# A change to a kernel

A Trainium2 kernel in raw Bass. Each change is traced through the code before it is run; then its result is given, and at the end why.

## The inputs

From the reference program:

~~~python
D_MODEL = 1024
BATCH = 1
SEQ = 512
DEPTH = 1
GRID_W = 64
CTX_LEN = 256
N_MOD = 6
DIFF_HEADS = 4
DIFF_DH = 64
DIFF_VD = 2 * DIFF_DH
ATTN_WIDTH = DIFF_HEADS * DIFF_VD
HY_WIDTH = D_MODEL - ATTN_WIDTH
HY_ORDER = 2
HY_DIRS = 2
HY_EMB_DIM = 33
HY_BANDS = (HY_EMB_DIM - 1) // 2
HY_FILTER_ORDER = 64
HY_DECAY_TARGET = 1e-2
HY_FAST_DECAY_PCT = 0.3
HY_SLOW_DECAY_PCT = 1.5
Q_COLS = DIFF_HEADS * 2 * DIFF_DH
K_COLS = Q_COLS
V_COLS = ATTN_WIDTH
HY_COLS = (HY_ORDER + 1) * HY_WIDTH
IN_COLS = Q_COLS + K_COLS + V_COLS + HY_COLS
MIX_WIDTH = ATTN_WIDTH + HY_WIDTH
D_FF = 2816
SHORT_CONV = 3
ROPE_BASE = 10000.0
QBLOCK = 128
EPS = 1e-6
F32 = jnp.float32
MEM_LEN = 256
MIX_WIDTH_2 = D_MODEL
HGRN_WIDTH = MIX_WIDTH_2 // 2
MLSTM_WIDTH = MIX_WIDTH_2 - HGRN_WIDTH
HGRN_HEADS = 4
HGRN_HEAD_DIM = HGRN_WIDTH // HGRN_HEADS
MLSTM_HEADS = 4
MLSTM_HEAD_DIM = MLSTM_WIDTH // MLSTM_HEADS
CONV_WIDTH = 5
XATTN_HEADS = 4
XATTN_HEAD_DIM = D_MODEL // XATTN_HEADS
CHUNK = 64
def setup_inputs(seed=0):
    out = dict(first_inputs(seed))
    for name, value in second_inputs(seed + 1).items():
        if name != "x":
            out[name + "_2"] = value
    return out
def setup_inputs(seed=0):
    import zlib
    import numpy as np
    out = dict(_drawn_inputs(seed))
    spreads = {}
    factors = {'norm_mix': 8.0,
     'norm_ffn': 8.0,
     'lam_q1': 8.0,
     'lam_k1': 8.0,
     'lam_q2': 3.715,
     'lam_k2': 24.747,
     'subln': 8.0,
     'hy_conv_b': 8.0,
     'hy_freq': 8.0,
     'hy_norm': 8.0,
     'ffn_conv_b': 8.0,
     'norm_xattn_2': 8.0,
     'norm_mem_2': 7.825,
     'hgrn_norm_2': 2.779,
     'mlstm_conv_b_2': 8.0,
     'mlstm_norm_2': 3.15,
     'norm_mlp_2': 6.518}
    for name, (base, spread) in spreads.items():
        noise = np.random.default_rng([zlib.crc32(name.encode()), seed]).standard_normal(out[name].shape)
        drawn = base * np.exp(spread * noise) if base else spread * noise
        out[name] = __import__('jax').numpy.asarray(drawn.astype(out[name].dtype))
    for name, factor in factors.items():
        out[name] = (out[name] * factor).astype(out[name].dtype)
    return out
~~~

## The kernel

This version passes the check below. Parts that the changes do not touch are left out, as marked.

~~~python
import math
from contextlib import ExitStack
import concourse.bass as bass
from concourse import mybir
import numpy as np
F32 = mybir.dt.float32
I32 = mybir.dt.int32
ALU = mybir.AluOpType
ACT = mybir.ActivationFunctionType
AX = mybir.AxisListType.X
P = 128
D = 1024
L = 512
CTX = 256
MEM = 256
KD = D // P
NT = L // P
HEADS = 4
DH = 64
# ... lines 20 to 29 left out
MH = FK2 // MQ
# ... lines 31 to 61 left out
def job_plan():
# ... lines 63 to 100 left out
    for half in range(2):
# ... lines 102 to 108 left out
    for n, kind in enumerate(slabs2):
# ... lines 110 to 116 left out
        if n % 3 == 2:
            h = 2 * (n // 3)
            if last:
                j += [f"ho_{h}", f"ho_{h + 1}", f"{kind}_2", f"norm_ho_{h}", f"{kind}_3", f"norm_ho_{h + 1}"]
            else:
# ... lines 122 to 134 stand in the diff
    j += [f"out2_{m}" for m in range(4)] + ["norm_mem"] + [f"out2_{m}" for m in range(4, KD)]
    j += [f"xk_{m}" for m in range(KD)] + ["norm_xa"] + [f"xv_{n}_{t}" for n in range(2) for t in range(2)]
# ... lines 137 to 172 left out
    for half in range(2):
# ... lines 174 to 190 left out
def operand_plan():
    rest = [(n, k) for n in ("hx1", "hc", "mix", "ffn", "hx", "mix2", "mem", "xa", "ao", "mlp") for k in range(KD)]
    return {k: i for i, k in enumerate(rest)}
def norm_plan():
# ... lines 195 to 201 stand in the diff
    for name, k in n:
        out[name] = (at, k)
# ... lines 204 to 210 left out
    half = 2 * np.arange(L // 2) + 1
# ... lines 212 to 220 left out
def two_blocks(nc, io, out_dram):
    tables = {n: nc.inline_tensor(v, name="table_" + n).ap() for n, v in transform_tables().items()}
    jobs = job_plan()
    slabs, slab_list = slab_plan()
    norms = norm_plan()
# ... lines 226 to 231 stand in the diff
        sems = {}
        def sem(name):
            if name not in sems:
                sems[name] = ctx.enter_context(nc.semaphore(name))
            return sems[name]
# ... lines 237 to 244 left out
        ones = sb("ones", [P, P])
        masks = sb("level_masks", [P, len(LEVELS), P], mybir.dt.uint8)
        silu = sb("silu_c", [P, KD, 2])
        mod = sb("mod", [P, 48, 2])
# ... lines 249 to 254 stand in the diff
        refs = sb("hgrn_refs", [P, 4, 16])
        eps = sb("eps", [P, 1])
        neg_taps = sb("neg_taps", [P, NT])
        pool_note = sb("pool_note", [P, 1])
        mod_note = sb("mod_note", [P, 1])
        rstd = sb("rstd", [P, 512])
# ... lines 261 to 265 left out
        def tile(a):
            return arena[:, a, :]
# ... lines 268 to 270 left out
        def pc(name, i=0, n=1):
            a = PCOL[name][0] + i
            return par[:, a:a + n]
# ... lines 274 to 276 left out
        ident = cc("ident")
# ... lines 278 to 307 left out
        sq = [tile(78), tile(79)]
# ... lines 309 to 327 left out
        hx = tiles(0, 8)
# ... lines 329 to 341 left out
        mix2 = tiles(50, 8)
        mq, mk, Vm = tiles(58, 4), tiles(62, 4), tiles(66, 4)
# ... lines 344 to 349 stand in the diff
        mD = {"f": [tile(24 + n) for n in range(NT)], "b": [tile(41)] + [tile(24 + n) for n in range(NT - 1, 0, -1)]}
# ... lines 351 to 356 stand in the diff
        memT, hm, kmem = (words(a, KD * MEM).rearrange("p (k t) -> p k t", k=KD) for a in (16, 20, 28))
        hm_lo, hm_hi = (parts(n, a, 4).rearrange("p a c -> p (a c)").rearrange("p (k t) -> p k t", k=KD)
                        for n, a in (("hm_lo", 20), ("hm_hi", 24)))
        vmem = words(32, 2 * D).rearrange("p (t e) -> p t e", t=2)
# ... lines 361 to 370 left out
        sq_ready, sq_used, sq_added = sem("sq_ready"), sem("sq_used"), sem("sq_added")
        rstd_ready, normed = sem("rstd_ready"), sem("normed")
        def full(eng, name):
            eng.wait_ge(psum_full, jobs[name] + 1)
            return PS[jobs[name] % 8]
        def done(eng, name):
            eng.wait_ge(psum_full, jobs[name] + 1)
        def free(ins, name):
            ins.then_inc(psum_free[jobs[name] % 8], 1)
        def evicted(eng, name):
            eng.wait_ge(psum_free[jobs[name] % 8], jobs[name] // 8 + 1)
# ... lines 382 to 387 left out
        def slab_halves(kind, n):
            words_ = FFH[n // 4] * 256 if kind == "down" else 4096
            s = slabs[kind, n][0] % 2
            return [(s, 0, words_ // 2), (s, words_ // 2, words_)]
        def high(kind, n):
# ... lines 393 to 401 stand in the diff
            if (0 if pooled else -1) < k < n - 1:
                c_[pooled] += 1
            sq_count.append(c_[pooled])
# ... lines 405 to 412 left out
        def _(sp):
            def load(dst, src, name):
                sp.dma_start(dst, src).then_inc(sem("ld_" + name), 16)
# ... lines 416 to 425 left out
            def put(s, dst, src):
                h = dst.shape[1] // 2
                for a, b in ((0, h), (h, dst.shape[1])):
                    sp.dma_start(dst[:, a:b], src[:, a:b]).then_inc(w_landed[s % 2], 16)
# ... lines 430 to 449 left out
            sp.wait_ge(sem("hx1_whole"), KD)
# ... lines 451 to 458 left out
            def up_slab(s, n):
                k = k8(s).rearrange("p k (a c) -> p k a c", a=2)
                for a in range(2):
                    src = up_v[:, :, a, 256 * n:256 * n + 256] if isinstance(n, int) else up_v[:, :, a, bass.ds(256 * n, 256)]
                    sp.dma_start(k[:, :, a, :], src).then_inc(w_landed[s % 2], 16)
# ... lines 464 to 469 left out
            for half in range(2):
# ... lines 471 to 475 left out
                with sp.Fori(0, count // 2 - 1) as i:
                    for n in range(2, 4):
                        sp.wait_ge(psum_full, j0 + 4 * (n - 1) + 8 * i)
# ... lines 479 to 484 left out
            for n in range(9):
# ... lines 486 to 491 stand in the diff
                slab("xv", n, io["w_xkv_2"], D + 512 * n)
# ... lines 493 to 499 left out
            with sp.Fori(0, MQ) as q:
                for n in range(4):
                    sp.wait_ge(psum_full, j0 + 4 * (n - 1) + 16 * q)
                    src = mu_v[:, :, bass.ds(512 * n + 1024 * q, 512)] if n < 2 else md_v[:, bass.ds(MH * q, MH), 512 * (n - 2):512 * (n - 1)]
                    put(s0 + n, k8(s0 + n), src)
            first = norms["norm_fin"][0]
            for k in range(KD):
                sp.wait_ge(normed, first + k + 1)
                sp.dma_start(out_dram[P * k:P * k + P, :], hx[:, k, :]).then_inc(sem("stored"), 16)
            sp.wait_ge(sem("stored"), 16 * KD)
        @block.tensor
        def _(pe):
            mm = nc.tensor.matmul
# ... lines 513 to 518 left out
            def begin(name):
                assert jobs[name] == nxt[0], (name, jobs[name], nxt[0])
                return open_bank(name)
            def end(ins):
                ins.then_inc(psum_full, 1)
                nxt[0] += 1
# ... lines 525 to 527 left out
                return W[:, s % 2, :].rearrange("p (k c) -> p k c", k=KD)
            def norm_sum(name, width=L):
# ... lines 530 to 543 stand in the diff
            def product(name, w, m, rhs, width=L, kk=KD):
                ps = begin(name)
                for k in range(kk):
                    ins = mm(ps[:, 0:width], w[:, k, P * m:P * m + P], rhs[:, k, 0:width], start=k == 0, stop=k == kk - 1)
# ... lines 548 to 587 left out
            def first_products(kind, op, x2, width=L, middle=None, at=KD):
                w = split_slab(kind, 0)
                hi, lo = (lambda k, m, w_=w_: w_[:, k, P * m:P * m + P] for w_ in w)
                together([open_bank(f"{kind}_{m}") for m in range(4)], hi, lo, x2,
                         lambda k: pe.wait_ge(x_hi, operand_no[op, k] + 1), lambda k: operand(op, k), end, middle, at, width)
# ... lines 593 to 635 left out
            for n, (o, c, m) in enumerate(SPECTRA):
                pe.wait_ge(sem("filter_ready"), NT * (o + 1))
                src = (Psum_f if c == "re" else Diff_f)[o]
# ... lines 639 to 764 left out
            def normed_upto(name):
                first, n = norms[name]
# ... lines 767 to 901 left out
            pe.wait_ge(sem("gate_a"), 2)
            ps = begin("acol")
# ... lines 904 to 914 stand in the diff
                for kind in ("num", "den"):
                    ps = begin(f"{kind}_{h}_{c}")
                    for n, j in enumerate(order):
# ... lines 918 to 921 left out
                        lo, hi = (P * j, L) if d == 0 else (0, P * j + P)
# ... lines 923 to 935 stand in the diff
                        norm_sum(f"norm_mo_{h - 1}")
# ... lines 937 to 1050 left out
        def _(act):
# ... lines 1052 to 1057 left out
            def split_w(kind, n):
                s = slabs[kind, n][0]
                act.wait_ge(w_landed[s % 2], 32 * (s // 2 + 1))
                for s_, a, b in slab_halves(kind, n):
                    A(high(kind, n)[:, a:b], W[:, s_, a:b], ACT.Copy).then_inc(w_hi, 1)
# ... lines 1063 to 1087 stand in the diff
                if first:
                    act.wait_ge(normed, first)
                free(A(rstd[:, 0:width], ps[:, 0:width], ACT.Ln, scale=1.0 / features, bias=eps[:]), name)
                evicted(act, name)
                A(rstd[:, 0:width], rstd[:, 0:width], ACT.Exp, scale=-0.5).then_inc(rstd_ready, 1)
            def norm_stat(name, src, width=L, features=D, before=None):
                norm_squares(name, src, width, before)
                norm_factor(name, width, features)
            loaded(act, "par")
            act.wait_ge(sem("ones_ready"), 1)
            A(silu[:].rearrange("p k c -> p (k c)"), pc("cc", 0, 16), ACT.Silu).then_inc(sem("silu_ready"), 1)
# ... lines 1099 to 1109 left out
            def decays(o):
                for i in range(8 * o, 8 * o + 8):
# ... lines 1112 to 1114 left out
                    A(dec[i % 2], delta[:, 512 * (2 * o + d):512 * (2 * o + d) + 512], ACT.Exp,
                      scale=neg_taps[:, t:t + 1]).then_inc(sem("dec_ready"), 1)
            def spectrum_out(o, c, m):
                dst = (Kre if c == "re" else Kim)[o]
# ... lines 1119 to 1127 left out
            A(lam[:, 0:2], lam[:, 0:2], ACT.Exp).then_inc(sem("lam_exp"), 1)
# ... lines 1129 to 1136 left out
            for n, (o, c, m) in enumerate(SPECTRA[5:]):
                spectrum_out(o, c, m)
                for k in range(2 * n, 2 * n + 2):
                    act.wait_ge(normed, norms["norm_x"][0] + k + 1)
                    split_x(hx1_hi[:, k, :], hx1[:, k, :], mod[:, k, 0:1])
            for k in range(6, KD):
                act.wait_ge(normed, norms["norm_x"][0] + k + 1)
                split_x(hx1_hi[:, k, :], hx1[:, k, :], mod[:, k, 0:1])
            norm_factor("norm_ctx", CTX)
            for k in range(KD):
                act.wait_ge(normed, norms["norm_ctx"][0] + k + 1)
# ... lines 1148 to 1164 left out
            def hyena_mid(m):
                ps = full(act, f"hy_{m}")
                A(u[:, m, :], ps[:], ACT.Identity, scale=pc("hy_conv_w", 12 + m), bias=pc("hy_conv_b", m)).then_inc(sem("hy_mid"), 1)
# ... lines 1168 to 1175 left out
            def attention_exp(n):
# ... lines 1177 to 1181 left out
                for m in (1, 0):
                    if m == 0 and n >= 2:
                        done(act, f"wt_{(n - 2) // NT}_{(n - 2) % NT}_1")
                    for e in range(2):
                        name = f"s_{h}_{t}_{m}_{e}"
                        ps = full(act, name)
                        A(abuf[n % 2][:, m, 384 * e:384 * e + 384], ps[:, 0:384], ACT.Exp, bias=st[:, 6 + m:7 + m],
                          scale=DH ** -0.5, accum_out=st[:, 8 + 2 * m + e:9 + 2 * m + e]).then_inc(
                              psum_free[jobs[name] % 8], 1)
            for n in range(HEADS * NT + 3):
# ... lines 1192 to 1199 left out
                if n in O_STEPS:
                    h = O_STEPS[n]
                    if h:
                        act.wait_ge(normed, norms[f"norm_o_{h - 1}"][0] + 1)
# ... lines 1204 to 1208 left out
            for o in range(2):
# ... lines 1210 to 1213 left out
                if o == 0:
                    for h in range(HEADS):
                        act.wait_ge(normed, sum(norms[f"norm_o_{h}"]))
# ... lines 1217 to 1219 left out
            norm_stat("norm_hy", lambda k: u[:, k, :], features=HW, before=lambda k: act.wait_ge(sem("z_done"), HC + k + 1))
            first, n = norms["norm_hy"]
            for k in range(n):
                act.wait_ge(normed, first + k + 1)
# ... lines 1224 to 1227 left out
            first, n = norms["norm_ffn"]
            for k in range(n):
                act.wait_ge(normed, first + k + 1)
                split_x(xn_hi[:, k, :], xn[:, k, :], mod[:, 24 + k, 0:1])
            def gelu_tiles(half, i, u_, following):
# ... lines 1233 to 1242 left out
                for n in (2 * u_, 2 * u_ + 1):
# ... lines 1244 to 1252 left out
                    A(f, PS[ja % 8][:], ACT.Identity, scale=w("ffn_conv_w", FK), bias=w("ffn_conv_b", 0)).then_inc(sem("ff_mid"), 1)
# ... lines 1254 to 1261 left out
            for half in range(2):
# ... lines 1263 to 1268 left out
                for n in range(1, 4):
                    split_w("down", 4 * half + n)
# ... lines 1271 to 1280 stand in the diff
            split_w("in2", 1)
            ps = full(act, "gates")
            free(A(zg, ps[:], ACT.Identity, bias=pc("gate_b")), "gates")
# ... lines 1284 to 1287 left out
            for d, (kind, lf, kk) in enumerate((("ff", lff, kf), ("fb", lfb, kb))):
                for m in range(HC):
# ... lines 1290 to 1293 left out
                    A(zbuf[n % 2], ps[:], ACT.Identity, bias=pc("b_in_2", 4 + n)).then_inc(sem("z_ready"), 1)
                    A(ebuf[n % 2], ps[:], ACT.Abs, bias=pc("b_in_2", 4 + n)).then_inc(psum_free[jobs[f"{kind}_{m}"] % 8], 1)
                    evicted(act, f"{kind}_{m}")
                    A(ebuf[n % 2], ebuf[n % 2], ACT.Exp, scale=-1.0).then_inc(sem("fe"), 1)
                    act.wait_ge(sem("fe"), 2 * n + 1)
                    A(ebuf[n % 2], ebuf[n % 2], ACT.Ln, bias=1.0).then_inc(sem("fe"), 1)
                    act.wait_ge(sem("kz_ready"), n + 1)
                    A(kk[:, 512 * m:512 * m + 512], kk[:, 512 * m:512 * m + 512], ACT.Exp).then_inc(sem("k_ready"), 1)
# ... lines 1302 to 1319 left out
            def decay_exp(hp, lev):
                n = steps.index((hp, lev))
                A_, B_ = AB[n % 2]
                if lev:
                    act.wait_ge(sem("EA_ready"), n - hp)
                    A(A_, A_, ACT.Exp).then_inc(sem("decay_A"), 1)
                    act.wait_ge(sem("EB_ready"), n - hp)
                    A(B_, B_, ACT.Exp).then_inc(sem("decay_B"), 1)
# ... lines 1328 to 1343 left out
            for n, kind in enumerate(["hi", "hg", "mq", "mk", "mv", "mo"]):
# ... lines 1345 to 1362 left out
                if n % 3 == 2:
                    hp = n // 3
                    for h in (2 * hp, 2 * hp + 1):
                        if hp:
                            act.wait_ge(normed, norms[f"norm_ho_{h - 2}"][0] + 1)
# ... lines 1368 to 1378 left out
            A(m_e[0:64, :], m_e[0:64, :], ACT.Exp, scale=-1.0).then_inc(sem("g_act"), 1)
            act.wait_ge(sem("g_act"), 4)
            A(m_e[0:64, :], m_e[0:64, :], ACT.Ln, bias=1.0).then_inc(sem("g_act"), 1)
# ... lines 1382 to 1385 left out
            A(m_g[0:64, :], m_g[0:64, :], ACT.Exp, scale=-1.0).then_inc(sem("gate_g"), 1)
# ... lines 1387 to 1389 left out
            A(acol[:, 256:512], acol[:, 0:256], ACT.Copy, scale=-1.0).then_inc(sem("acol_minus"), 1)
            act.wait_ge(normed, sum(norms["norm_ho_3"]))
# ... lines 1392 to 1400 stand in the diff
                    else:
                        for j in range(NT):
                            evicted(act, f"g_{h - 1}_{j}")
                row = 32 * d + h
                order = range(NT) if d == 0 else range(NT - 1, -1, -1)
                act.wait_ge(sem("acol_minus"), 1)
                for n, j in enumerate(order):
                    b = slice(P * j, P * j + P)
                    c0 = 256 + 64 * j + row
                    A(m_diag[d][:, P * n:P * n + P], ps[:, b], ACT.Relu, scale=-1.0, bias=acol[:, c0:c0 + 1]).then_inc(sem("D_relu"), 1)
# ... lines 1411 to 1419 stand in the diff
                norm_squares(f"norm_mo_{h}", lambda k: m_h[h % 2], before=lambda k: act.wait_ge(sem("mh_ready"), h + 1))
            def inverse_limit(h, d):
                c = "fb"[d]
                ps = full(act, f"den_{h}_{c}")
# ... lines 1424 to 1430 stand in the diff
            for h in range(-1, HEADS):
                if h + 1 < HEADS:
                    for d, c in enumerate("fb"):
# ... lines 1434 to 1445 left out
                if h:
                    act.wait_ge(normed, sum(norms[f"norm_mo_{h - 1}"]))
# ... lines 1448 to 1452 left out
            act.wait_ge(normed, sum(norms["norm_mo_3"]))
# ... lines 1454 to 1457 left out
            first, n = norms["norm_mem"]
            for k in range(n):
                act.wait_ge(normed, first + k + 1)
# ... lines 1461 to 1468 left out
            first = norms["norm_xa"][0]
            for n in range(2):
# ... lines 1471 to 1473 left out
                for k in range(4 * n, 4 * n + 4):
                    act.wait_ge(normed, first + k + 1)
# ... lines 1476 to 1512 left out
            first, n = norms["norm_mlp"]
            for k in range(n):
                act.wait_ge(normed, first + k + 1)
# ... lines 1516 to 1518 left out
            def mlp_part(q, last):
                for n in range(4):
# ... lines 1521 to 1525 left out
                    for m in range(4 * n, 4 * n + 4) if n < 2 else ():
# ... lines 1527 to 1536 left out
                        A(sq_hi[:, m, :], r, ACT.Square).then_inc(sem("sq_hi"), 1)
# ... lines 1538 to 1542 left out
        def _(dve):
            V = nc.vector
            links = [0]
            def link(ins):
                links[0] += 1
# ... lines 1548 to 1554 stand in the diff
                for k in range(n):
# ... lines 1556 to 1564 stand in the diff
                dve.wait_ge(x_hi, operand_no[name, k] + 1)
                if shift is None:
# ... lines 1567 to 1604 left out
            def mod_products(s, rows_):
                acc = mod_acc[s % 2]
                for k in rows_:
                    i = KD * (s - SUMMED_MODS[0]) + k
                    dve.wait_ge(sem(f"ld_mod_row{i % 4}"), 16 * (i // 4 + 1))
                    row = mod_ring[i % 4]
                    g = silu[:, k, 0:1]
                    if k == 0:
                        done(dve, f"modc_{s - 2}")
                        V.tensor_scalar(acc, row, g, None, ALU.mult).then_inc(sem("mod_added"), 1)
# ... lines 1615 to 1618 left out
                    if k == KD - 1:
                        dve.wait_ge(sem("mod_added"), i + 1)
                        V.tensor_copy(mod_note[:], eps[:]).then_inc(sem("mod_summed"), 1)
# ... lines 1622 to 1809 left out
            link(V.scalar_tensor_tensor(gain_f[:], mod[:, 32:40, 0], 1.0, pc("norm_ffn", 0, 8), ALU.add, ALU.mult))
# ... lines 1811 to 1813 left out
            def gate_tiles(half, i, u_, following):
# ... lines 1815 to 1825 left out
                for n in (2 * u_, 2 * u_ + 1):
# ... lines 1827 to 1833 left out
                    V.scalar_tensor_tensor(f[:, 1:L], PS[ja % 8][:, 0:L - 1], w(0), f[:, 1:L], ALU.mult, ALU.add).then_inc(sem("ff_tap"), 1)
                    dve.wait_ge(sem("ff_tap"), t0 + n + 1 + 4 * i)
                    V.scalar_tensor_tensor(f[:, 0:L - 1], PS[ja % 8][:, 1:L], w(2 * FK), f[:, 0:L - 1], ALU.mult, ALU.add).then_inc(psum_free[ja % 8], 1)
# ... lines 1837 to 1845 left out
            def half_out(kind, half, gain, after):
                for m in range(KD):
# ... lines 1848 to 1852 left out
                    free(V.scalar_tensor_tensor(x[:, m, :], ps[:], g, x[:, m, :], ALU.mult, ALU.add), f"{kind}_{n}")
                    if m % 2 == 0:
# ... lines 1855 to 1860 stand in the diff
                    gate_tiles(half, i, 1, None)
                last = FFH[half] // 2 - 4
                for u_ in range(last):
                    gate_tiles(half, 2, u_, None if u_ < last - 1 else ("down", 4 * half))
# ... lines 1865 to 1876 stand in the diff
            for d, (lf, kk, C) in enumerate(((lff, kf, Fc), (lfb, kb, Gc))):
                for m in range(HC):
# ... lines 1879 to 1984 left out
            def head_out(h):
# ... lines 1986 to 1989 left out
                V.tensor_tensor(mix2[:, h, :], b, mix2[:, h, :], ALU.mult).then_inc(normed, 1)
# ... lines 1991 to 2022 left out
            V.tensor_tensor(m_a[0:64, :], m_ig[0:64, :], m_F[0:64, :], ALU.subtract).then_inc(sem("gate_a"), 1)
            dve.wait_ge(sem("gate_a"), 1)
            scans(m_R, m_a, ALU.max)
            V.tensor_tensor(m_g[0:64, :], m_F[0:64, :], m_R[0:64, :], ALU.add).then_inc(sem("gate_m"), 1)
            V.tensor_scalar(m_R[0:64, :], m_R[0:64, :], -1.0, None, ALU.mult).then_inc(sem("gate_a"), 1)
# ... lines 2028 to 2033 left out
            def head_scores(h, d, c):
                if h:
                    done(dve, f"den_{h - 1}_{c}")
# ... lines 2037 to 2046 stand in the diff
                    if d == 0:
                        ins.then_inc(sem("S_ready"), 1)
                    else:
                        if n == 0:
                            dve.wait_ge(sem("S_ready"), NT * (h + 1))
                        free(ins, f"g_{h}_{j}")
# ... lines 2053 to 2060 stand in the diff
            def lstm_out(h):
                rstd_is(f"norm_mo_{h}")
# ... lines 2063 to 2065 left out
                V.tensor_tensor(mix2[:, 4 + h, :], r_, mix2[:, 4 + h, :], ALU.mult).then_inc(normed, 1)
                dve.wait_ge(normed, sum(norms[f"norm_mo_{h}"]))
            for h in range(-1, HEADS):
# ... lines 2069 to 2077 left out
                if h + 1 < HEADS:
                    for d, c in enumerate("fb"):
                        head_scores(h + 1, d, c)
# ... lines 2081 to 2086 stand in the diff
                for m in tiles_:
                    ps = full(dve, f"{kind}_{m}")
                    free(V.tensor_tensor(x[:, m, :], ps[:], x[:, m, :], ALU.add), f"{kind}_{m}")
# ... lines 2090 to 2178 left out
        def _(pool):
            G = nc.gpsimd
            G.memset(eps[:], EPS)
# ... lines 2182 to 2196 stand in the diff
            for i in range(KD * len(SUMMED_MODS)):
                s, k = divmod(i, KD)
# ... lines 2199 to 2203 left out
            for k in range(KD):
                G.tensor_tensor(hx1[:, k, :], hx1_lo[:, k, :].bitcast(F32), hx1_hi[:, k, :].bitcast(F32), ALU.add).then_inc(sem("hx1_whole"), 1)
            def spectrum_sums(o):
                for m in range(HC - 1):
                    ta, tb = hyt[m % 2]
                    pool.wait_ge(sem("spec"), 2 * (HC * o + m + 1))
                    G.tensor_tensor(Y[:, m, :], Y[:, m, :], ta, ALU.subtract).then_inc(sem("y_added"), 1)
                    evicted(pool, f"Zre_{o}_{m}")
                    evicted(pool, f"Zim_{o}_{m}")
                    G.tensor_tensor(Y[:, 4 + m, :], Y[:, 4 + m, :], tb, ALU.add).then_inc(sem("y_added"), 1)
            spectrum_sums(0)
            spectrum_sums(1)
            def split_half(kind, n, e):
                s, a, b = slab_halves(kind, n)[e]
                pool.wait_ge(w_hi, 2 * split_no[kind, n] + e + 1)
                G.tensor_tensor(W_lo[:, s, a:b], W[:, s, a:b], W_hi[:, s, a:b].bitcast(F32), ALU.subtract).then_inc(w_lo, 1)
# ... lines 2220 to 2227 left out
            G.memset(wgate, 0.0).then_inc(sem("wgate_zero"), 1)
            pool.wait_ge(sem("wgate_zero"), 1)
            for g in range(4):
# ... lines 2231 to 2237 stand in the diff
            load(tiles(82, 2), io["bias_rows"].partition_broadcast(P).rearrange("p (a t) -> p a t", a=2), "bias_rows")
            steps = hgrn_steps()
            for m in range(HC):
                evicted(pool, f"hq_{m}")
            for hp, lev in steps:
# ... lines 2243 to 2245 left out
                if lev == 0:
                    G.tensor_copy(pool_note[:], eps[:]).then_inc(sem("B_ready"), 1)
                else:
                    pool.wait_ge(sem("decay_B"), n - hp)
                    G.tensor_tensor(B_, B_, q_, ALU.mult).then_inc(sem("B_ready"), 1)
# ... lines 2251 to 2253 left out
            for h in range(HEADS):
                for d in range(2):
                    for n, j in enumerate(range(NT) if d == 0 else range(NT - 1, -1, -1)):
                        if n == 0:
                            pool.wait_ge(sem("D_diag"), 2 * h + d + 1)
                        if h:
# ... lines 2260 to 2267 stand in the diff
            for name in ("norm_xa", "norm_mlp", "norm_fin"):
                add_squares(name)
# ... lines 2270 to 2353 left out
~~~

## The check

Each version is built for the chip and then run in the instruction-level simulator with its race detector on. The run must end, and the outputs must be finite and agree with the reference within bounds. A version can fail by a data race, a semaphore race, a deadlock, NaN or inf, wrong values, a read of memory that it has not written, or a refusal by the build. The simulator fills memory that was never written with NaN and refuses most reads of bytes that still belong to an earlier tile.

## Change 1, to the kernel above

~~~diff
--- before.py
+++ after.py
@@ -122,13 +122,13 @@
                 j += [f"ho_{h}", f"ho_{h + 1}", f"norm_ho_{h}", f"norm_ho_{h + 1}"]
     j += ["acol"]
     for h in range(-1, HEADS):
-        if h + 1 < HEADS:
-            j += [f"br_{h + 1}_{d}" for d in "fb"]
+        if h < 0:
+            j += [f"br_0_{d}" for d in "fb"]
         if h >= 0:
-            j += [f"num_{h}_f", f"den_{h}_f", f"bg_{h}_f"]
+            j += [f"num_{h}_f", f"den_{h}_f"]
             if h:
                 j += [f"norm_mo_{h - 1}"]
-            j += [f"num_{h}_b", f"den_{h}_b", f"bg_{h}_b"]
+            j += [f"num_{h}_b", f"den_{h}_b"]
         if h + 1 < HEADS:
             j += [f"g_{h + 1}_{t}" for t in range(NT)]
     j += [f"norm_mo_{HEADS - 1}"]
@@ -195,7 +195,7 @@
     n = [("norm_x", KD), ("norm_ctx", KD)]
     n += [(f"norm_o_{h}", 1) for h in range(HEADS)]
     n += [("norm_hy", HC)]
-    n += [("norm_ffn", KD), ("norm_mid", KD), ("norm_mix2", KD)]
+    n += [("norm_ffn", KD), ("norm_mix2", KD), ("norm_mid", KD)]
     n += [(f"norm_ho_{h}", 1) for h in range(HEADS)] + [(f"norm_mo_{h}", 1) for h in range(HEADS)]
     n += [("norm_mem", KD), ("norm_xa", KD), ("norm_mlp", KD), ("norm_fin", KD)]
     out, at = {}, 0
@@ -226,6 +226,7 @@
     split_no = split_plan(slab_list)
     operand_no = operand_plan()
     NJ = len(jobs)
+    gate_rows = nc.dram_tensor("gate_rows", (2, 64, L), F32).ap()
     with ExitStack() as ctx:
         def sb(name, shape, dt=F32):
             return ctx.enter_context(nc.sbuf_tensor(name, shape, dt))
@@ -249,6 +250,7 @@
         gain_x = sb("gain_x", [P, KD])
         gain_c = sb("gain_c", [P, KD])
         gain_f = sb("gain_f", [P, KD])
+        gain_mix2 = sb("gain_mix2", [P, KD])
         subln = sb("subln_scaled", [P, 1])
         lam = sb("lam", [P, 4])
         stat = sb("softmax_stats", [P, 2, 16])
@@ -344,6 +346,7 @@
         wgate = words(44, 1024).rearrange("p (k c) -> p k c", k=KD)
         zg, reset = tile(80), tile(81)
         hrow, mrow = tile(82), tile(83)
+        r_mid, r_mix = tile(24), tile(25)
         ho_buf = [tile(81), tile(82)]
         m_ig, m_e, m_lf, m_F, m_a, m_R, m_g = (tile(a) for a in range(16, 23))
         acol = tile(23)
@@ -351,6 +354,7 @@
         m_t, m_h = tile(29), [tile(28), tile(30)]
         m_den = [tile(31), tile(16)]
         m_diag = [tile(17), tile(18)]
+        br_rows, bg_rows = [[tile(8 + 2 * h + d) for d in range(2)] for h in range(HEADS - 1)], [tile(14), tile(15)]
         S2 = [tiles(32, 4), tiles(36, 4)]
         tri = words(40, 2 * P).rearrange("p (d t) -> p d t", d=2)
         mix2_lo, mix2_hi = parts("mix2_lo", 50, 8), parts("mix2_hi", 42, 8)
@@ -393,9 +397,15 @@
             if kind in W_hi_in:
                 return W_hi_in[kind]
             return W_hi_in2[n % 2] if kind == "in2" else W_hi[:, slabs[kind, n][0] % 2, :]
-        norm_acc = {"norm_x": 50, "norm_ctx": 51, "norm_hy": 60, "norm_ffn": 80, "norm_mid": 80, "norm_mem": 83, "norm_xa": 83, "norm_mlp": 83, "norm_fin": 83}
+        norm_acc = {"norm_x": 50, "norm_ctx": 51, "norm_hy": 60, "norm_ffn": 80, "norm_mid": 80, "norm_mix2": 81, "norm_mem": 83, "norm_xa": 83, "norm_mlp": 83, "norm_fin": 83}
         norm_names = list(norms)
-        sq_list = [(name, k, n) for name, (first, n) in norms.items() for k in range(n)]
+        sq_list = []
+        for name, (first, n) in norms.items():
+            if name == "norm_mid":
+                sq_list += [(pair, k, n) for k in range(n) for pair in ("norm_mid", "norm_mix2")]
+            elif name != "norm_mix2":
+                sq_list += [(name, k, n) for k in range(n)]
+        sq_at = {(name, k): i for i, (name, k, n) in enumerate(sq_list)}
         sq_count, c_ = [], {True: 0, False: 0}
         for name, k, n in sq_list:
             pooled = name in norm_acc
@@ -486,6 +496,24 @@
                 slab("in2", n, io["w_in_2"], 512 * n)
             for n in range(2):
                 slab("out2", n, io["w_out_2"], 512 * n)
+            done(sp, "ho_3")
+            sp.wait_ge(sem("gate_a"), 2)
+            sp.wait_ge(sem("gate_g"), 1)
+            for n, rows_ in enumerate((m_R, m_g)):
+                sp.dma_start(gate_rows[n], rows_[0:64, :]).then_inc(sem("gate_rows"), 16)
+            sp.wait_ge(sem("gate_rows"), 32)
+            def row(dst, n, r, name):
+                sp.dma_start(dst, gate_rows[n, r].partition_broadcast(P)).then_inc(sem(name), 16)
+            for h in range(1, HEADS):
+                for d in range(2):
+                    row(br_rows[h - 1][d], 0, 32 * d + h, f"ld_br{d}")
+                if h == 1:
+                    for d in range(2):
+                        row(bg_rows[d], 1, 32 * d, f"ld_bg{d}")
+            for h in range(1, HEADS):
+                for d in range(2):
+                    sp.wait_ge(sem("den_max"), 2 * h + d - 1)
+                    row(bg_rows[d], 1, 32 * d + h, f"ld_bg{d}")
             for n in range(2):
                 slab("xk", n, io["w_xkv_2"], 512 * n)
             for n in range(2):
@@ -530,14 +558,16 @@
                 first, n = norms[name]
                 ps = begin(name)
                 if name in norm_acc:
-                    pe.wait_ge(sq_added, sq_count[first + n - 2])
+                    pe.wait_ge(sq_added, sq_count[sq_at[name, n - 2]])
                     mm(ps[:, 0:width], ones[:], tile(norm_acc[name])[:, 0:width], start=True, stop=False)
-                    pe.wait_ge(sq_ready, first + n)
-                    end(mm(ps[:, 0:width], ones[:], sq[(first + n - 1) % 2][:, 0:width], start=False, stop=True))
+                    i = sq_at[name, n - 1]
+                    pe.wait_ge(sq_ready, i + 1)
+                    end(mm(ps[:, 0:width], ones[:], sq[i % 2][:, 0:width], start=False, stop=True))
                     return
                 for k in range(n):
-                    pe.wait_ge(sq_ready, first + k + 1)
-                    ins = mm(ps[:, 0:width], ones[:], sq[(first + k) % 2][:, 0:width], start=k == 0, stop=k == n - 1)
+                    i = sq_at[name, k]
+                    pe.wait_ge(sq_ready, i + 1)
+                    ins = mm(ps[:, 0:width], ones[:], sq[i % 2][:, 0:width], start=k == 0, stop=k == n - 1)
                     if k < n - 1:
                         ins.then_inc(sq_used, 1)
                 end(ins)
@@ -904,11 +934,10 @@
             for t in range(NT):
                 ins = nc.tensor.transpose(ps[:, 64 * t:64 * t + 64], m_a[0:64, P * t:P * t + P], ident[0:64, 0:64])
             end(ins)
-            pe.wait_ge(sem("gate_g"), 1)
             for m in range(HC):
                 pe.wait_ge(sem("mqk_ready"), 2 * HC)
                 evicted(pe, f"mv_{m}")
-            sels = [[ident[0:64, 32 * d + h:32 * d + h + 1].to_broadcast([64, P]) for d in range(2)] for h in range(HEADS)]
+            sels = [ident[0:64, 32 * d:32 * d + 1].to_broadcast([64, P]) for d in range(2)]
             def state_output(h, d):
                 c = "fb"[d]
                 order = range(NT) if d == 0 else range(NT - 1, -1, -1)
@@ -923,13 +952,11 @@
                         lhs = Vm[:, j, P * h:P * h + P] if kind == "num" else ones[:]
                         ins = mm(ps[:, lo:hi], lhs, S2[d][:, j, lo:hi], start=n == 0, stop=n == NT - 1)
                     end(ins)
-                ps = begin(f"bg_{h}_{c}")
-                end(mm(ps[:], sels[h][d], m_g[0:64, :], start=True, stop=True))
             for h in range(-1, HEADS):
-                if h + 1 < HEADS:
+                if h < 0:
                     for d, c in enumerate("fb"):
-                        ps = begin(f"br_{h + 1}_{c}")
-                        end(mm(ps[:], sels[h + 1][d], m_R[0:64, :], start=True, stop=True))
+                        ps = begin(f"br_0_{c}")
+                        end(mm(ps[:], sels[d], m_R[0:64, :], start=True, stop=True))
                 if h >= 0:
                     state_output(h, 0)
                     if h:
@@ -1063,25 +1090,26 @@
             def split_x(dst, src, bias=None):
                 f = ACT.Copy if bias is None else ACT.Identity
                 A(dst, src, f, **({} if bias is None else {"bias": bias})).then_inc(x_hi, 1)
+            def square_tile(name, k, src, width=L, scale=None):
+                i = sq_at[name, k]
+                if i >= 2:
+                    pname, pk, pn = sq_list[i - 2]
+                    if pk == pn - 1:
+                        done(act, pname)
+                    elif pname not in norm_acc:
+                        act.wait_ge(sq_used, sq_count[i - 2])
+                    elif pk:
+                        act.wait_ge(sq_added, sq_count[i - 2])
+                dst = tile(norm_acc[name]) if name in norm_acc and k == 0 else sq[i % 2]
+                A(dst[:, 0:width], src, ACT.Square, **({} if scale is None else {"scale": scale})).then_inc(sq_ready, 1)
             def norm_squares(name, src, width=L, before=None):
-                first, n = norms[name]
                 at = norm_names.index(name)
                 if at and name in norm_acc:
                     done(act, norm_names[at - 1])
-                for k in range(n):
-                    i = first + k
-                    if i >= 2:
-                        pname, pk, pn = sq_list[i - 2]
-                        if pk == pn - 1:
-                            done(act, pname)
-                        elif pname not in norm_acc:
-                            act.wait_ge(sq_used, sq_count[i - 2])
-                        elif pk:
-                            act.wait_ge(sq_added, sq_count[i - 2])
+                for k in range(norms[name][1]):
                     if before:
                         before(k)
-                    dst = tile(norm_acc[name]) if name in norm_acc and k == 0 else sq[i % 2]
-                    A(dst[:, 0:width], src(k), ACT.Square).then_inc(sq_ready, 1)
+                    square_tile(name, k, src(k), width)
             def norm_factor(name, width=L, features=D):
                 first = norms[name][0]
                 ps = full(act, name)
@@ -1271,10 +1299,21 @@
                 if half == 0:
                     split_w("up", FFH[0] // 2)
             log_exp_tables()
-            norm_stat("norm_mid", lambda k: x[:, k, :], before=lambda k: evicted(act, f"down_{KD + k}"))
-            split_w("in2", 0)
-            act.wait_ge(normed, sum(norms["norm_mid"]))
-            norm_stat("norm_mix2", lambda k: x[:, k, :])
+            done(act, "norm_ffn")
+            for k in range(KD):
+                evicted(act, f"down_{KD + k}")
+                square_tile("norm_mid", k, x[:, k, :])
+                square_tile("norm_mix2", k, x[:, k, :], scale=pc("final_norm", k))
+                if k == KD - 2:
+                    split_w("in2", 0)
+            ps = full(act, "norm_mid")
+            free(A(r_mid, ps[:], ACT.Ln, scale=1.0 / D, bias=eps[:]), "norm_mid")
+            evicted(act, "norm_mid")
+            A(r_mid, r_mid, ACT.Exp, scale=-0.5).then_inc(sem("mid_ready"), 1)
+            evicted(act, "norm_mix2")
+            A(r_mix, r_mix, ACT.Ln, scale=1.0 / D, bias=eps[:]).then_inc(sem("mix2_log"), 1)
+            act.wait_ge(sem("mix2_log"), 1)
+            A(r_mix, r_mix, ACT.Exp, scale=-0.5).then_inc(sem("mix2_ready"), 1)
             for k in range(KD):
                 act.wait_ge(normed, norms["norm_mix2"][0] + k + 1)
                 split_x(hx_hi[:, k, :], hx[:, k, :])
@@ -1392,9 +1431,12 @@
             for k in range(HC):
                 split_x(mix2_hi[:, k, :], mix2[:, k, :])
             def decay(h, d, c):
-                name = f"br_{h}_{c}"
-                ps = full(act, name)
-                if h:
+                if h == 0:
+                    name = f"br_{h}_{c}"
+                    ps = full(act, name)
+                else:
+                    act.wait_ge(sem(f"ld_br{d}"), 16 * h)
+                    ps = br_rows[h - 1][d]
                     act.wait_ge(sem("D_masked"), 8 * (h - 1) + 4 * d + 4)
                     if d == 0:
                         act.wait_ge(sem("S_ready"), NT * h)
@@ -1411,9 +1453,10 @@
                 for n, j in enumerate(order[:-1]):
                     lo, hi = (P * j + P, L) if d == 0 else (0, P * j)
                     ins = A(mD[c][n][:, lo:hi], ps[:, lo:hi], ACT.Exp, bias=acol[:, 64 * j + row:64 * j + row + 1])
-                    if n < 2:
+                    if n < 2 or h:
                         ins.then_inc(sem("D_far"), 1)
-                free(ins, name)
+                if h == 0:
+                    free(ins, name)
                 act.wait_ge(sem("D_relu"), 4 * (2 * h + d + 1))
                 A(m_diag[d], m_diag[d], ACT.Exp, scale=-1.0).then_inc(sem("D_diag"), 1)
             def head_squares(h):
@@ -1424,7 +1467,7 @@
                 if h:
                     evicted(act, f"num_{h - 1}_{c}")
                 free(A(m_den[d], ps[:], ACT.Abs), f"den_{h}_{c}")
-                evicted(act, f"bg_{h}_{c}")
+                act.wait_ge(sem("den_max"), 2 * h + d + 1)
                 A(m_den[d], m_den[d], ACT.Ln).then_inc(sem("den_log"), 1)
                 act.wait_ge(sem("den_log"), 2 * h + d + 1)
                 A(m_den[d], m_den[d], ACT.Exp, scale=-1.0).then_inc(sem("den_inverse"), 1)
@@ -1548,7 +1591,7 @@
                 ins.then_inc(sem("dve_step"), 1)
                 dve.wait_ge(sem("dve_step"), links[0])
             def rstd_is(name):
-                dve.wait_ge(rstd_ready, list(norms).index(name) + 1)
+                dve.wait_ge(rstd_ready, [n_ for n_ in norms if n_ not in ("norm_mix2", "norm_mid")].index(name) + 1)
             def normalise(name, src, gain, dst, width=L, before=None):
                 first, n = norms[name]
                 rstd_is(name)
@@ -1556,9 +1599,10 @@
                     if before:
                         before(k)
                     V.scalar_tensor_tensor(dst(k), src(k), gain(k), rstd[:, 0:width], ALU.mult, ALU.mult).then_inc(normed, 1)
-            def split_w(kind, n):
+            def split_w(kind, n, halves=(0, 1)):
                 no = split_no[kind, n]
-                for i, (s, a, b) in enumerate(slab_halves(kind, n)):
+                for i in halves:
+                    s, a, b = slab_halves(kind, n)[i]
                     dve.wait_ge(w_hi, 2 * no + i + 1)
                     V.tensor_tensor(W_lo[:, s, a:b], W[:, s, a:b], high(kind, n)[:, a:b].bitcast(F32), ALU.subtract).then_inc(w_lo, 1)
             def split_x(name, k, lo, value, hi, shift=None):
@@ -1855,6 +1899,8 @@
                         following = (kind, 4 * half + m // 2 + 1) if m < KD - 2 else after
                         if following:
                             split_w(*following)
+                    if half and m >= KD - 2:
+                        split_w("in2", 0, (m - KD + 2,))
             for half in range(2):
                 with dve.Fori(0, 2) as i:
                     gate_tiles(half, i, 0, None)
@@ -1865,12 +1911,21 @@
                 half_out("down", half, True, ("up", FFH[0] // 2) if half == 0 else None)
             for n in range(16):
                 evicted(dve, f"down_{n}")
-            normalise("norm_mid", lambda k: x[:, k, :], lambda k: pc("final_norm", k), lambda k: x[:, k, :])
-            split_w("in2", 0)
-            dve.wait_ge(normed, sum(norms["norm_mid"]))
-            normalise("norm_mix2", lambda k: x[:, k, :], lambda k: pc("norm_mix_2", k), lambda k: hx[:, k, :])
+            link(V.tensor_tensor(gain_mix2[:], pc("final_norm", 0, KD), pc("norm_mix_2", 0, KD), ALU.mult))
+            dve.wait_ge(sem("mid_ready"), 1)
+            ps = full(dve, "norm_mix2")
+            link(V.tensor_tensor(r_mix, ps[:], r_mid, ALU.mult))
+            free(V.tensor_tensor(r_mix, r_mix, r_mid, ALU.mult), "norm_mix2")
+            dve.wait_ge(normed, sum(norms["norm_ffn"]))
+            dve.wait_ge(sem("mix2_ready"), 1)
+            link(V.tensor_tensor(rstd[:], r_mid, r_mix, ALU.mult))
+            for k in range(KD):
+                V.scalar_tensor_tensor(hx[:, k, :], x[:, k, :], gain_mix2[:, k:k + 1], rstd[:], ALU.mult, ALU.mult).then_inc(normed, 1)
             for k in range(KD):
                 split_x("hx", k, hx_lo[k], hx[:, k, :], hx_hi[:, k, :])
+            dve.wait_ge(normed, sum(norms["norm_mix2"]))
+            for k in range(KD):
+                V.scalar_tensor_tensor(x[:, k, :], x[:, k, :], pc("final_norm", k), r_mid, ALU.mult, ALU.mult).then_inc(normed, 1)
             split_w("in2", 1)
             link(V.memset(reset, 1.0))
             link(V.memset(reset.rearrange("p (j t) -> p j t", j=NT)[:, :, 0:1], 0.0))
@@ -2037,10 +2092,10 @@
                 for n, j in enumerate(range(NT) if d == 0 else range(NT - 1, -1, -1)):
                     lo, hi = (P * j, L) if d == 0 else (0, P * j + P)
                     dve.wait_ge(sem("D_masked"), 8 * h + 4 * d + n + 1)
-                    if n < 2:
-                        dve.wait_ge(sem("D_far"), 2 * (2 * h + d) + n + 1)
-                    elif n == 2:
+                    if h == 0 and n == 2:
                         evicted(dve, f"br_{h}_{c}")
+                    elif n < 3:
+                        dve.wait_ge(sem("D_far"), (3 * (2 * h + d) - 4 if h else 2 * d) + n + 1)
                     g = full(dve, f"g_{h}_{j}")
                     ins = V.scalar_tensor_tensor(S2[d][:, j, lo:hi], g[:, lo:hi], float(P) ** -0.5, mD[c][n][:, lo:hi],
                                                  ALU.mult, ALU.mult)
@@ -2053,8 +2108,8 @@
             def head_sum(h, d):
                 c = "fb"[d]
                 evicted(dve, f"den_{h}_{c}")
-                bg = full(dve, f"bg_{h}_{c}")
-                free(V.tensor_tensor(m_den[d], m_den[d], bg[:], ALU.max), f"bg_{h}_{c}")
+                dve.wait_ge(sem(f"ld_bg{d}"), 16 * (h + 1))
+                V.tensor_tensor(m_den[d], m_den[d], bg_rows[d], ALU.max).then_inc(sem("den_max"), 1)
                 dve.wait_ge(sem("den_inverse"), 2 * h + d + 1)
                 num = full(dve, f"num_{h}_{c}")
                 free(V.tensor_tensor(m_t if d else m_h[h % 2], num[:], m_den[d], ALU.mult), f"num_{h}_{c}")
@@ -2081,6 +2136,8 @@
                 if h > 0:
                     k = HC + h - 1
                     split_x("mix2", k, mix2_lo[:, k, :], mix2[:, k, :], mix2_hi[:, k, :])
+                    if h < HEADS - 1:
+                        split_w("out2", 0, (h - 1,))
             lstm_out(HEADS - 1)
             split_x("mix2", KD - 1, mix2_lo[:, KD - 1, :], mix2[:, KD - 1, :], mix2_hi[:, KD - 1, :])
             def residual(kind, tiles_):
@@ -2182,15 +2239,16 @@
             G.memset(ones[:], 1.0).then_inc(sem("ones_ready"), 1)
             def load(dst, src, name):
                 pool.dma_start(dst, src).then_inc(sem("ld_" + name), 16)
+            def add_square(name, k, width=L):
+                i = sq_at[name, k]
+                acc = tile(norm_acc[name])[:, 0:width]
+                pool.wait_ge(sq_ready, i + 1)
+                if k > 1:
+                    pool.wait_ge(sq_added, sq_count[sq_at[name, k - 1]])
+                G.tensor_tensor(acc, acc, sq[i % 2][:, 0:width], ALU.add).then_inc(sq_added, 1)
             def add_squares(name, width=L):
-                first, n = norms[name]
-                acc = tile(norm_acc[name])[:, 0:width]
-                for k in range(1, n - 1):
-                    i = first + k
-                    pool.wait_ge(sq_ready, i + 1)
-                    if k > 1:
-                        pool.wait_ge(sq_added, sq_count[i] - 1)
-                    G.tensor_tensor(acc, acc, sq[i % 2][:, 0:width], ALU.add).then_inc(sq_added, 1)
+                for k in range(1, norms[name][1] - 1):
+                    add_square(name, k, width)
             add_squares("norm_x")
             add_squares("norm_ctx", CTX)
             done(pool, "KOim_1_1")
@@ -2231,7 +2289,9 @@
                 with nc.allow_non_contiguous_dma("four gate columns"):
                     pool.dma_start(wgate[:, :, 32 * g:32 * g + 4], io["w_in_2"][:, 4608 + 4 * g:4612 + 4 * g].rearrange(
                         "(k p) c -> p k c", p=P)).then_inc(sem("ld_wgate"), 16)
-            add_squares("norm_mid")
+            for k in range(1, KD - 1):
+                for name in ("norm_mid", "norm_mix2"):
+                    add_square(name, k)
             done(pool, "ff_3")
             load(masks_f, io["masks"].rearrange("p (n t) -> p n t", t=P), "masks")
             done(pool, "fb_3")
@@ -2260,8 +2320,6 @@
                             evicted(pool, f"g_{h - 1}_{j}")
                         G.tensor_tensor(mD["fb"[d]][n][:, P * j:P * j + P], m_diag[d][:, P * n:P * n + P], tri[:, d, :],
                                         ALU.mult).then_inc(sem("D_masked"), 1)
-                if h >= 2:
-                    split_half("out2", 0, h - 2)
             done(pool, "norm_mo_3")
             load(memT, io["memT"].rearrange("(k p) t -> p k t", p=P), "mem")
             add_squares("norm_mem", MEM)
~~~

### Trace

1. Hunks in order.
- Job plan: `br_h` remains for h=0 only, `bg_*` is gone, PSUM numbering shifts.
- Norm plan: mix2 now precedes mid.
- New DRAM `gate_rows`; new `gain_mix2`; `r_mid`/`r_mix` on tiles 24/25; `br_rows` on 8–13; `bg_rows` on 14/15.
- `norm_acc` gains tile 81; `sq_list` interleaves mid and mix2; `sq_at` is added.
- SP stores `m_R`, `m_g` and broadcasts rows on `ld_br{d}`, `ld_bg{d}`.
- PE: `norm_sum` indices, the `gate_g` wait and the `bg` products change.
- ACT: `square_tile`, the mid/mix2 factors, and `decay` with its `D_far` increments.
- DVE: `rstd_is`, combined gain, half splits, `D_far` waits, `den_max`.
- Pool: `add_square`, the interleaved adds, and the out2 split removed.

2. Does the interleaved square ring collide? Squares before mid number 8+8+4+4+8 = 32. Mid k is therefore at 32+2k and mix2 k at 33+2k, using `sq[0]` and `sq[1]`. At k=0 both go to accumulators 80 and 81. At k=1, index i-2 is a k=0 entry needing no wait, and `done(act, "norm_ffn")` covers the earlier ring uses. At k=2, ACT waits for the add of k=1 by `sq_added`. At k=7 it waits for the add of k=6. Pool orders each accumulator with `sq_count[sq_at[name, k - 1]]`. PE uses the k=6 add count and the k=7 square count. The ring holds.

3. Is the combined norm the same arithmetic? The mix2 squares carry `scale=pc("final_norm", k)`, and their sum is multiplied by `r_mid` twice. That is the sum of squares of the normalised x. `rstd = r_mid * r_mix`, with gain final_norm times norm_mix_2, gives the two-stage result. `link` orders the DVE intermediates. ACT waits by `evicted`, then `mix2_log`. Both inverse roots reach DVE through `mid_ready` and `mix2_ready`. The product is right.

4. Are `normed` and `rstd_ready` still counted properly? DVE writes eight hx tiles, then eight x tiles, matching the new norm order. `rstd_is` drops the two names that no longer use `norm_factor`. The next factor waits for the complete earlier `normed` count before overwriting `rstd`. These counts agree.

5. Do the stored gate rows have producers? `m_R` gets its negation with `gate_a` reaching 2, and SP waits for 2. `m_g` is finished by `gate_g`. The two stores add 32, and SP waits 32 before reading `gate_rows`. Row `32*d+h` is within 64. DRAM reads follow completed writes.

6. Can a bg row be overwritten during use? For h=0 DVE waits `ld_bg{d} >= 16`, then takes the max and increments `den_max`. SP loads h=1,d=0 after `den_max >= 1` and d=1 after 2. At h=3 the waits are 5 and 6. DVE then requires 64 on each d. Each reload follows the consuming max, and ACT waits `den_max` before Ln. This ring is ordered.

7. What about `ld_br{d}`? SP issues h=1, 2 and 3 into different tiles, adding 16 each to one semaphore per d, with no intervening consumer wait. ACT uses 16, 32, 48. The Trainium skill's DMA page says DMAs in flight on one semaphore can fill an earlier threshold. Thus 16 is not, on the chip, proof that h=1 has wholly landed. The lines show a possible fault here; whether the simulator gives same-queue DMAs an order is not settled by them.

8. Run the altered `D_far` counter. At h=0 each direction has three far Exps (`order[:-1]` has three entries). Only n=0 and n=1 increment `D_far`; n=2 frees `br_0_c`. The count is 2 after f and 4 after b. At h=1 all three increment because of `n < 2 or h`: f brings 5, 6, 7 and b brings 8, 9, 10.

9. The DVE threshold is `(3 * (2 * h + d) - 4 if h else 2 * d) + n + 1`. At h=0 it is 1, 2 for f and 3, 4 for b, as needed, with `evicted` serving n=2. At h=1,d=0 it is 3, 4, 5 where 5, 6, 7 are needed. The first two are already met by head 0, and n=2 proves only the first head-1 Exp. At h=1,d=1 it is 6, 7, 8 against 8, 9, 10. At h=3,d=1 it is 18, 19, 20 against 20, 21, 22. The shortage is two everywhere after head 0.

10. Does `D_masked` close it? DVE first waits `8*h + 4*d + n + 1`. Pool's multiply waits `D_diag`, which ACT increments on the diagonal Exp issued after the far Exps. Before that Exp ACT waits `D_relu`, incremented by the Relus, not by far Exps. The chain therefore proves completion of the diagonal operation, and the far writes stand earlier in ACT's queue. Elsewhere DVE waits its own `S_ready` before the ops of n=1 to 3 free g, and waits `mod_added` before the note copy signals `mod_summed`. The skill's PSUM page gives ACT a strict FIFO queue, but does not state that this makes an earlier write visible to another engine.

11. The accesses overlap. ACT writes `mD[c][n][:, lo:hi]`; DVE's `scalar_tensor_tensor` reads the complete range including the far columns. For head 1 forward, n=0, ACT writes columns 128–511 and DVE reads 0–511. `full(dve, "g_1_0")` proves only a PE product. The far write and this read lack a direct edge. These tiles held head 0 values, so neither NaN nor an unwritten read follows.

12. Other places: `split_w("in2", 0, (m-KD+2,))` yields halves 0 and 1 at m=6 and 7. `split_w("out2", 0, (h-1,))` yields halves 0 and 1 at h=1 and 2, replacing Pool's two. Earlier users of tiles 8–15, 24 and 25 are partly in omitted lines, so no fault is assigned there.

13. Weighing: the `D_far` shortage is a fixed arithmetic error at every later head and leaves SBUF writes and reads without a direct completion wait. The shared `ld_br` count is a second hazard, met slightly earlier, of the semaphore kind. The likelier report is a data race on `mD`; the main uncertainties are implicit ACT completion order and treatment of the shared DMA count.

Verdict before the run: it fails with a data race (chance of passing: 17 in 100).

### Result

The version failed with a semaphore race.

~~~text
SemaphoreRace: Activation (I-7952) waits for semaphore $138 ld_br0 >= 16, which can be met by SP (I-278) (incremented it to 16) and also by SP (I-284) (incremented it to 48): on hardware the wait may pass after either.
~~~

## Trying a fix

Step 7 found this: Activation's `ld_br0 >= 16` is the head 1 wait, SP's I-278 the head 1 row, I-284 the head 3 row reaching 48. SP must wait for each row before issuing that direction's next. The `D_far` shortage of step 9 is mended too.

~~~diff
--- before.py
+++ after.py
@@ -507,4 +507,6 @@
             for h in range(1, HEADS):
                 for d in range(2):
+                    if h > 1:
+                        sp.wait_ge(sem(f"ld_br{d}"), 16 * (h - 1))
                     row(br_rows[h - 1][d], 0, 32 * d + h, f"ld_br{d}")
                 if h == 1:
@@ -2096,5 +2098,5 @@
                         evicted(dve, f"br_{h}_{c}")
                     elif n < 3:
-                        dve.wait_ge(sem("D_far"), (3 * (2 * h + d) - 4 if h else 2 * d) + n + 1)
+                        dve.wait_ge(sem("D_far"), (3 * (2 * h + d) - 2 if h else 2 * d) + n + 1)
                     g = full(dve, f"g_{h}_{j}")
                     ins = V.scalar_tensor_tensor(S2[d][:, j, lo:hi], g[:, lo:hi], float(P) ** -0.5, mD[c][n][:, lo:hi],
~~~

Each later `ld_br` increment now follows the increments that the earlier wait counts, for both directions, with no new semaphore. SP waits only for its own loads, so no cycle arises. `D_far` now asks for 5 at head 1 and 22 last, exactly the 22 increments given. The remaining risk is a fault after this point, in tile reuse or slab order resting on left-out lines. Chance of passing: 80 in 100.

The patched version passed the check.

The run confirms that the `ld_br` race is gone and no other fault is reported, though not on a chip. The SP wait cures the fault, but gives up the overlap of each direction's h=1, h=2 and h=3 row loads. The need of the `D_far` hunk is not proven. `gate_rows` waits for its full 32 and `ld_bg{d}` reloads follow `den_max`, so neither needs the same mend.

## Why change 1 failed

The Trainium skill's DMA page gives the rule: two DMAs in flight on one semaphore can meet a threshold with partial increments of each. Among DMAs that each add 16, an increment that a wait did not count is safe only when ordered after the wait or after the increments it counted. Before the change ACT took these rows from PSUM through `full(act, name)`, with no DMA. On a chip the changed wait could let ACT read a partly landed row.

The trace in hindsight. Step 7 found the fault, with the right waits 16, 32 and 48. It then left open "whether the simulator gives same-queue DMAs an order", and step 13 ranked it below `D_far`. The missing wait between the loads and the check's semaphore-race category supported ranking it first.

Steps 8 and 9 count `D_far` correctly: after head 0 each threshold is two short. Steps 10 and 13 turned that into an expected race by treating a later ACT completion as no proof of the earlier far writes. Step 10 had itself traced the chain: DVE waits `D_masked`, Pool's multiply waits `D_diag`, and ACT's diagonal Exp increments `D_diag` after the far Exps on the same queue. The failing run names only `ld_br0`, and the patched version mends both places together. The patched threshold counts the far Exps directly and does not rest on that chain.

`ld_bg{d}` differs from `ld_br{d}`: each reload waits for `den_max`, after DVE has met the previous count.

To carry over. When several DMAs raise one semaphore, check for each wait that every DMA it does not count is issued after that wait, or after the increments it does count have arrived. Otherwise treat that threshold as a semaphore race, even on one issuing queue.
